# A change to a kernel

A Trainium2 kernel in raw Bass. Each change is traced through the code before it is run; then its result is given, and at the end why.

## The inputs

From the reference program:

~~~python
D_MODEL = 1024
BATCH = 1
SEQ = 256
DEPTH = 2
CHUNK = 64
N_META = 16
D_MIX = D_MODEL
D_POOL = D_MIX // 4
D_CONV = D_MIX // 4
D_RET = D_MIX - D_POOL - D_CONV
POOL_WINDOWS = (2, 4, 8, 16)
N_POOL_GROUPS = len(POOL_WINDOWS)
POOL_GROUP = D_POOL // N_POOL_GROUPS
CONV_WIDTH = 31
RET_HEADS = 4
RET_HEAD_DIM = D_RET // RET_HEADS
ROPE_BASE = 10000.0
D_FF = ((8 * D_MODEL // 3 + 63) // 64) * 64
D_IN = D_POOL + 2 * D_CONV + 4 * D_RET
DEEPNORM_ALPHA = (2.0 * DEPTH) ** 0.25
DEEPNORM_BETA = (8.0 * DEPTH) ** -0.25
LN_EPS = 1e-5
HEAD_DIM = 64
Q_BLOCK = 128
EPS = 1e-6
NEG_INF = -1e30
A_HEADS = 8
A_PATTERNS = ((128, 1), (512, 4), (2048, 16))
B_HEADS = 4
B_DK = 64
B_DV = 128
B_GATE_RANK = 16
B_GATE_TAU = 16.0
B_CHUNK = 64
C_HEADS = 8
C_KV_HEADS = 2
C_WINDOW = 128
D_HEADS = 8
D_Q_RANK = 384
D_KV_RANK = 256
D_NOPE = 64
D_ROPE = 32
D_V = 64
D_FF_2 = -(-8 * D_MODEL // (3 * 256)) * 256
L0_IN = sum(L0_IN_SIZES)
L0_MIX = A_HEADS * HEAD_DIM + B_HEADS * B_DV
def setup_inputs(seed=0):
    out = dict(first_inputs(seed))
    for name, value in second_inputs(seed + 1).items():
        if name != "x":
            out[name + "_2"] = value
    return out
def setup_inputs(seed=0):
    import zlib
    import numpy as np
    out = dict(_drawn_inputs(seed))
    spreads = {}
    factors = {'conv_db': 3.476,
     'conv_ln_b': 6.91,
     'norm_ffn_post_2': 3.329,
     'gla_norm_2': 3.473,
     'mla_q_norm_2': 8.0,
     'mla_kv_norm_2': 7.509}
    for name, (base, spread) in spreads.items():
        noise = np.random.default_rng([zlib.crc32(name.encode()), seed]).standard_normal(out[name].shape)
        drawn = base * np.exp(spread * noise) if base else spread * noise
        out[name] = __import__('jax').numpy.asarray(drawn.astype(out[name].dtype))
    for name, factor in factors.items():
        out[name] = (out[name] * factor).astype(out[name].dtype)
    return out
~~~

## The kernel

This version passes the check below. Parts that the changes do not touch are left out, as marked.

~~~python
from contextlib import ExitStack
import numpy as np
import concourse.bass as bass
from concourse import mybir
F32 = mybir.dt.float32
F32R = mybir.dt.float32r
I32 = mybir.dt.int32
ALU = mybir.AluOpType
ACT = mybir.ActivationFunctionType
AX = mybir.AxisListType
P = 128
D = 1024
KD = D // P
# ... lines 14 to 16 left out
LAYERS = 2
# ... lines 18 to 24 left out
UP_BLOCKS = 2 * KD
# ... lines 26 to 28 left out
IN_GROUPS = [2] * 10 + [1] * 2
OUT_CHUNKS = KD // 2
EVEN_GROUPS = [2] * 12 + [1]
# ... lines 32 to 37 left out
DEFER_UP, DEFER_IN = 4, 3
# ... lines 39 to 43 left out
class Seen:
    def __init__(self):
        self.n = {}
    def at(self, sem, ahead):
        return self.n.get(sem.name, 0) + ahead
    def skip(self, sem, by):
        self.n[sem.name] = self.n.get(sem.name, 0) + by
    def next(self, sem, by=1):
        self.skip(sem, by)
        return self.at(sem, 0)
class Stream:
# ... lines 55 to 60 left out
    def slot(self, ahead):
        return (self.c + ahead) % 2
def region(*spans):
    spans = [list(s) for s in spans]
    def take(size):
        size = -(-size // 32) * 32
        for s in spans:
            if s[1] - s[0] >= size:
                s[0] += size
                return s[0] - size
        raise AssertionError((size, spans))
    take.spans = spans
# ... lines 73 to 81 left out
def forward(nc, a):
    with ExitStack() as ctx:
# ... lines 84 to 156 left out
        q_ffn = place("q_ffn", [P, 2, 2, T], offset=ghi_at + 16 * T4)
        q_in = place("q_in", [P, 2, 2, T], offset=sig_at)
# ... lines 159 to 216 left out
        ps = [ctx.enter_context(nc.psum_tensor(f"bank{i}", [P, 512], F32)) for i in range(8)]
# ... lines 218 to 256 left out
        var_done = sem("var_done")
# ... lines 258 to 266 left out
        up_free = sem("up_free")
# ... lines 268 to 270 left out
        z_copied = sem("z_copied")
# ... lines 272 to 362 left out
        def same_banks(u, start):
            v = u - 1 if u <= start else u - 2
            return v if v >= 0 and unit_banks(v, start)[0] is unit_banks(u, start)[0] else None
# ... lines 366 to 370 left out
        def _(sp):
# ... lines 372 to 377 left out
            def load(src, blocks, ahead, pairs=0):
                slot = st.slot(ahead)
                sp.wait_ge(w_ready, st.value(ahead, pairs, 1))
                sp.dma_start(raw[:, slot, 0:blocks * P], src).then_inc(loaded[slot], 16)
            def ffn(i):
                for name, n, blocks in (("up_w", FT, UP_BLOCKS), ("down_w", KD, DOWN_BLOCKS)):
                    src = a[name].rearrange("f c p n -> (f c) p n")
                    ahead = 0
                    if i == 0 and name == "up_w":
                        half = UP_BLOCKS // 2 * P
# ... lines 388 to 399 left out
            for l in range(LAYERS):
                ffn(l * 2)
                straight([(a["in_w"][l, c, :, 0:n * KD * P], n * KD) for c, n in enumerate(IN_GROUPS)])
                straight([(a["out_w"][l, c], 2 * KD) for c in range(OUT_CHUNKS)])
                ffn(l * 2 + 1)
            straight([(a["even_w"][c, :, 0:n * KD * P], n * KD) for c, n in enumerate(EVEN_GROUPS)])
# ... lines 406 to 418 left out
        def _(pool):
# ... lines 420 to 426 left out
            def add_tiles(ready, source, n):
                for m in range(1, KD - 1):
                    pool.wait_ge(ready, seen.at(ready, m + 1))
# ... lines 430 to 434 left out
            def residual_sums(taken):
                pool.wait_ge(affine, seen.next(affine, KD))
                pool.wait_ge(m0_copied, seen.next(m0_copied))
                for k in range(taken, KD):
                    pool.tensor_tensor(h[:, k, :], h[:, k, :], m0[:], ALU.subtract).then_inc(hm_ready, 1)
                for k in range(1, KD):
                    pool.wait_ge(y_ready, seen.at(y_ready, k + 1))
                    if k > 1:
                        pool.wait_ge(acc_added, seen.next(acc_added))
                    pool.tensor_tensor(acc[:], acc[:] if k > 1 else y[:, 0, :], y[:, k, :], ALU.add)\
                        .then_inc(acc_added if k < KD - 1 else acc_ready, 1)
                    pool.wait_ge(squared, seen.at(squared, k + 1))
                    if k > 1:
                        pool.wait_ge(acc2_added, seen.next(acc2_added))
                    pool.tensor_tensor(acc2[:], acc2[:] if k > 1 else sqb[:, 0, :], sqb[:, k % 2, :], ALU.add)\
                        .then_inc(acc2_added if k < KD - 1 else acc2_ready, 1)
                seen.skip(y_ready, KD)
                seen.skip(squared, KD)
# ... lines 453 to 462 left out
            for l in range(LAYERS):
                residual_sums(1)
# ... lines 465 to 468 left out
                def product(i):
                    if i >= 3:
                        pool.wait_ge(conv_sum, seen.at(conv_sum, i - 1))
# ... lines 472 to 476 left out
                for i in range(1, TAPS):
                    if i + 1 < TAPS:
                        product(i + 1)
                    pool.wait_ge(conv_mul, seen.at(conv_mul, i))
                    pool.wait_ge(conv_sum, seen.at(conv_sum, i))
# ... lines 482 to 485 left out
                residual_sums(2)
                if l == LAYERS - 1:
# ... lines 488 to 492 left out
                residual_sums(1)
                if l < LAYERS - 1:
# ... lines 495 to 511 left out
        def _(pe):
            seen, st = Seen(), Stream()
            def mm3(out, w, x, first, last):
                pe.matmul(out, w[0], x[0], start=first, stop=False)
                pe.matmul(out, w[0], x[1], start=False, stop=False)
                return pe.matmul(out, w[1], x[0], start=False, stop=last)
            def wpair(slot, b, n=1):
                return w_hi[:, slot, b * P:(b + n) * P], w_lo[:, slot, b * P:(b + n) * P]
            def hpair(k, lo=0, n=T):
                return hs(h_hi, k, lo, n), hs(h_lo, k, lo, n)
# ... lines 522 to 534 left out
            def shift():
                pe.wait_ge(y0_ready, seen.at(y0_ready, 1))
                pe.matmul(ps[6][:, 0:T], ones[:], y[:, 0, :], start=True, stop=True).then_inc(m0_ready, 1)
            def residual_sums():
                pe.wait_ge(acc_ready, seen.next(acc_ready))
                pe.matmul(ps[6][:, 0:T], ones[:], acc[:], start=True, stop=True).then_inc(mean_ready, 1)
                pe.wait_ge(acc2_ready, seen.next(acc2_ready))
                pe.matmul(ps[7][:, 0:T], ones[:], acc2[:], start=True, stop=True).then_inc(var_ready, 1)
                seen.skip(squared, KD)
            def upair(k):
                return us(u_hi, k, 0, U), us(u_lo, k, 0, U)
            def first_chunk(tiles, banks, n, slot, half=False):
                for k in range(KD):
                    if half and k == KD // 2:
                        pe.wait_ge(w_ready, chunk_is_split(0))
                    pe.wait_ge(h_ready, seen.next(h_ready))
                    lasts = [mm3(bank[:, 0:n], wpair(slot, k * tiles + e), hpair(k, 0, n), k == 0, k == KD - 1)
                             for e, bank in zip(range(tiles), banks)]
# ... lines 553 to 564 stand in the diff
                    if prelude and c == 0:
# ... lines 566 to 575 stand in the diff
                        for e in range(2):
                            for k in range(KD):
                                last = mm3(ps[2 * j + e][:, 0:n], wpair(slot, 2 * k + e), hpair(k, 0, n),
                                           k == 0, k == KD - 1)
                    last.then_inc(chunk_used, 1)
                def down(i, j):
                    slot = st.slot(j)
                    pe.wait_ge(w_ready, chunk_is_split(j, i))
                    if not isinstance(i, int) or i:
                        pe.wait_ge(y_ready, seen.at(y_ready, i * 2 + (j - 1)))
                    if isinstance(i, int) and (i, j) == (0, 0):
                        pe.wait_ge(g_ready, seen.at(g_ready, FT - 2))
                    for k in range(FT):
                        if isinstance(i, int) and (i, j, k) == (0, 0, FT - 2):
                            pe.wait_ge(g_ready, seen.at(g_ready, FT))
                        last = mm3(ps[4 + j][:, 0:n], wpair(slot, k), (g_hi[:, k, 0:n], g_lo[:, k, 0:n]),
# ... lines 592 to 595 left out
                for c in range(shifted + 2):
                    up(c // 2, c % 2, c)
                with pe.Fori(shifted // 2 + 1, FT // 2) as i:
# ... lines 599 to 601 left out
                seen.skip(up_free, FT)
# ... lines 603 to 614 left out
            def project_first(tiles, n=T):
                if 0 in tiles:
                    pe.wait_ge(w_ready, chunk_is_split(0))
                for k in tiles:
                    pe.wait_ge(mix_ready, seen.next(mix_ready))
                    lasts = [mm3(ps[4 + e][:, 0:n], wpair(st.slot(0), e * KD + k),
                                 (g_hi[:, k, 0:n], g_lo[:, k, 0:n]), k == 0, k == KD - 1) for e in range(2)]
                if KD - 1 in tiles:
                    lasts[0].then_inc(tile_ready, 1)
                    lasts[1].then_inc(chunk_used, 1)
            def project_out(n=T):
                for c in range(1, OUT_CHUNKS):
                    pe.wait_ge(w_ready, chunk_is_split(c))
                    for e in range(2):
                        if n == T and c == 1:
                            pe.wait_ge(y0_ready, seen.at(y0_ready, e + 1))
                        else:
                            pe.wait_ge(y_ready, seen.at(y_ready, 2 * c + e - 1))
                        for k in range(KD):
                            last = mm3(ps[4 + e][:, 0:n], wpair(st.slot(c), e * KD + k),
# ... lines 635 to 640 left out
                    seen.skip(y_ready, KD)
                    seen.skip(y0_ready, 2)
                else:
# ... lines 644 to 673 stand in the diff
                    else:
                        for e in range(tiles):
                            bank_is_free(z)
                            if c == shifted:
                                last = lasts[e]
# ... lines 679 to 689 stand in the diff
                    between(c)
                st.c += len(sizes)
                pe.wait_ge(copied, seen.next(copied, z))
# ... lines 693 to 702 left out
            for l in range(LAYERS):
                ffn(T, DEFER_UP if l else 0, l == 0)
                in_tiles(IN_GROUPS, IN_ORDER, VALUES, [m for _, m in KTOK], 4, z_copied, T, lambda c: None, DEFER_IN)
# ... lines 706 to 720 left out
                def scores(hd):
                    for t, (lo, m) in enumerate(KTOK):
                        n = 3 * hd + t
                        if n >= 4:
                            pe.wait_ge(ret_p, seen.at(ret_p, n - 3))
                        pe.matmul(ps[n % 4][0:m, 0:T], kT[:, hd, lo:lo + m], qT[:, hd, :],
                                  start=True, stop=True).then_inc(ret_s, 1)
                def values(hd):
                    if hd >= 2:
                        pe.wait_ge(ret_oc, seen.at(ret_oc, hd - 1))
                    for t, (lo, m) in enumerate(KTOK):
                        pe.wait_ge(ret_p, seen.at(ret_p, 3 * hd + t + 1))
# ... lines 733 to 735 left out
                def mean(hd):
                    if hd == 0:
                        pe.wait_ge(small_done, seen.next(small_done, 2))
                    else:
                        pe.wait_ge(ret_cent, seen.at(ret_cent, hd))
                    pe.wait_ge(ret_oc, seen.at(ret_oc, hd + 1))
                    pe.matmul(ps[6][:, 0:T], ones[:], o_c[:, hd, :], start=True, stop=True).then_inc(ret_mean, 1)
                def variance(hd):
                    if hd:
                        pe.wait_ge(ret_std, seen.at(ret_std, hd))
                    pe.wait_ge(ret_sqd, seen.at(ret_sqd, hd + 1))
# ... lines 747 to 772 left out
            residual_sums()
            def attention(u, units, start, base, q, k, v, ready, v_ready):
                if u < units:
# ... lines 776 to 778 left out
                    if before is not None:
# ... lines 780 to 784 left out
                if 0 <= u - 3 < units:
# ... lines 786 to 790 left out
                    if before is not None:
# ... lines 792 to 798 left out
                if 0 <= u - 2 < units:
# ... lines 800 to 803 left out
                    if before is not None:
# ... lines 805 to 827 left out
            in_tiles(EVEN_GROUPS, EVEN_ORDER, EVEN_TOKEN, (P, P), 3, z2_copied, S, between)
# ... lines 829 to 902 left out
            for j in range(4):
                if j >= 2:
                    pe.wait_ge(kn_copied, j - 1)
                for k in range(2):
                    last = mm3(ps[j % 2][:, 0:S], wpair(st.slot(0), 8 * k + j), latent(3 + k, 0, S), k == 0, k == 1)
                last.then_inc(kn_ready, 1)
            step_cd(2)
            for t in range(2):
                for k in range(2):
                    last = mm3(ps[2 + t][:, 0:512], latent(3 + k, t * P, P), wpair(st.slot(0), 8 * k + 4, 4),
# ... lines 913 to 917 left out
            for c in range(2):
                pe.wait_ge(w_ready, chunk_is_split(1 + c))
                for e in range(4):
# ... lines 921 to 923 left out
                    for k in range(3):
                        last = mm3(ps[z % 4][:, 0:S], wpair(st.slot(1 + c), 3 * e + k), latent(k, 0, S),
# ... lines 926 to 945 left out
        def _(act):
            seen, st = Seen(), Stream()
            def split_next(blocks, pairs=0, ahead=1):
                if blocks:
                    slot = st.slot(ahead)
                    act.wait_ge(loaded[slot], st.loads(ahead, pairs))
                    act.wait_ge(chunk_used, st.value(ahead, pairs))
                    act.activation(w_hi[:, slot, 0:blocks * P], raw[:, slot, 0:blocks * P], ACT.Copy)\
                        .then_inc(w_hi_done, 1)
            def vcol(l, col):
                return vec[:, l, col:col + 1]
            def squares(source, ready, n):
                for k in range(KD):
                    if ready is not None:
# ... lines 960 to 965 left out
            def shifted_tile(l, i, k):
                act.wait_ge(y_ready, seen.next(y_ready))
                if (l, i) != LAST_NORM:
                    act.activation(us(u_hi, k, 0, T), y[:, k, :], ACT.Identity, scale=vcol(l, V_LN + 16 * i + k))\
                        .then_inc(u_hi_done, 1)
                if k == 0 and (l, i) != LAST_NORM:
                    gain = vec[:, l, V_LN + 16 * i:V_LN + 16 * i + KD]
                    bias = vec[:, l, V_LN + 16 * i + KD:V_LN + 16 * i + 2 * KD]
                    act.activation(ucol(u_hi, T), gain, ACT.Copy, scale=-1.0)
                    act.activation(ucol(u_hi, T + 1), bias, ACT.Copy).then_inc(gb_done, 1)
                if k >= 2:
                    act.wait_ge(acc2_added, seen.at(acc2_added, max(1, k - 2)))
                act.activation(sqb[:, k % 2, :], y[:, k, :], ACT.Square).then_inc(squared, 1)
            def residual_deviation():
                seen.skip(acc2_added, KD - 2)
                act.wait_ge(mu_ready, seen.next(mu_ready))
                act.activation(musq[:], mu[:], ACT.Square).then_inc(musq_ready, 1)
                seen.skip(var_ready, 1)
                act.wait_ge(var_done, seen.next(var_done))
                act.activation(std[:], musq[:], ACT.Sqrt, bias=eps[:, 2:3]).then_inc(std_ready, 1)
            def normed_tile(l, i, k):
                if k % 2 == 0:
                    act.wait_ge(t_ready, seen.next(t_ready))
                gain, bias = vcol(l, V_LN + 16 * i + k), vcol(l, V_LN + 16 * i + KD + k)
                act.activation(hs(h_hi, k), y[:, k, :], ACT.Identity, scale=gain, bias=bias)
                act.activation(h[:, k, :], y[:, k, :], ACT.Identity, scale=gain, bias=bias).then_inc(affine, 1)
# ... lines 992 to 997 left out
            def post_norm(early):
                split_next(early)
                deviation(S)
                seen.skip(normed, KD)
            def square_tile(m):
                act.wait_ge(y_ready, seen.at(y_ready, m + 1))
                f = bass.ds(m, 1)
                act.activation(sq[:, f, 0:S], y[:, f, 0:S], ACT.Square).then_inc(squared, 1)
            def ffn(after, n=T, l=None, i=None, norm=None):
                def silu(j, i, c):
                    act.wait_ge(chunk_used, st.value(j, i, 2))
                    if norm is not None and c in (DEFER_UP, DEFER_UP + 1):
                        act.wait_ge(g_hi_done, seen.at(g_hi_done, c - 1))
                    act.activation(sig[:, j, 0:n], ps[2 * j][:, 0:n], ACT.Silu).then_inc(silu_ready, 1)
                def deferred_silu(c):
                    act.wait_ge(q_ready, seen.next(q_ready))
                    if c >= 2:
                        act.wait_ge(g_hi_done, seen.at(g_hi_done, c - 1))
                    act.activation(sig[:, c % 2, :], q_ffn[:, c % 2, 0, :], ACT.Silu, bias=wgb[:, 2 * (c % 2), 1:2])\
# ... lines 1017 to 1025 stand in the diff
                        normed_tile(*norm, k)
                    split_next(UP_BLOCKS, 0, 4)
                    for k in range(6, KD):
                        normed_tile(*norm, k)
                    deferred_silu(2)
                    split_next(UP_BLOCKS, 0, 5)
                    deferred_silu(3)
                def up(i, j, last):
                    c = 2 * i + j if isinstance(i, int) else None
                    if norm is not None and c is not None and c < DEFER_UP:
# ... lines 1036 to 1038 left out
                    if c != (DEFER_UP if norm is not None else 0):
                        split_next(DOWN_BLOCKS if last else UP_BLOCKS, i, j + 1)
                    silu(j, i, c)
                pairs_of(act, FT, up, DEFER_UP + 2 if norm is not None else 2)
                st.c += FT
                seen.skip(g_hi_done, FT)
                if n == T:
                    for k in range(KD):
                        split_next(DOWN_BLOCKS if k + 1 < KD else after, 0, k + 1)
                        if k:
                            shifted_tile(l, i, k - 1)
                    st.c += KD
                    shifted_tile(l, i, KD - 1)
# ... lines 1052 to 1058 left out
            def tile_is_ready(ahead, e, tiles):
                if e == tiles - 1:
                    act.wait_ge(chunk_used, st.value(ahead, 0, 2))
                else:
# ... lines 1063 to 1083 stand in the diff
                act.activation(g_hi[:, k, 0:n], y[:, k, 0:n], ACT.Copy, scale=BRANCH_MIX if n == T else 1.0)\
                    .then_inc(mix_hi, 1)
            def project_out(n=T, l=None):
                for c in range(OUT_CHUNKS):
                    if c:
                        split_next(2 * KD if c + 1 < OUT_CHUNKS else UP_BLOCKS, 0, c + 1)
# ... lines 1090 to 1092 left out
                    elif c:
                        shifted_tile(l, 1, 2 * c - 2)
                        shifted_tile(l, 1, 2 * c - 1)
# ... lines 1096 to 1099 left out
                else:
                    shifted_tile(l, 1, KD - 2)
                    shifted_tile(l, 1, KD - 1)
# ... lines 1103 to 1113 left out
            for k in range(KD):
                if k in (0, 2):
                    lo, hi = k * UP_BLOCKS // 4 * P, (k + 2) * UP_BLOCKS // 4 * P
# ... lines 1117 to 1124 left out
            split_next(UP_BLOCKS, 0, 1)
            act.wait_ge(consts_loaded, 16 * 6)
            for l in range(LAYERS):
                ffn(IN_GROUPS[0] * KD, T, l, 0, (l - 1, 2) if l else None)
                split_next(IN_GROUPS[1] * KD, 0, 1)
                residual_deviation()
                def copy(z, bank):
                    if z < 2:
                        last = act.activation(xpad[:, z, 16:16 + T], bank[:, 0:T], ACT.Copy)
                    elif z < 4:
                        last = act.activation(ca[:, z - 2, :], bank[:, 0:T], ACT.Copy)
                    elif z < 6:
                        last = act.activation(cg[:, z - 4, :], bank[:, 0:T], ACT.Sigmoid)
                    elif z in QK:
                        i = z - QK[0]
                        if i >= 2:
                            act.wait_ge(rope_ready, seen.at(rope_ready, i - 1))
# ... lines 1142 to 1144 left out
                    elif z in VALUES:
# ... lines 1146 to 1154 left out
                    last.then_inc(z_copied, 1)
                def deferred_copy(c):
                    act.wait_ge(q_ready, seen.next(q_ready))
                    dst, fn = ((ca, ACT.Identity), (cg, ACT.Sigmoid), (xpad, ACT.Identity))[c]
                    for e in range(2):
                        out = dst[:, e, 16:16 + T] if dst is xpad else dst[:, e, :]
# ... lines 1161 to 1174 stand in the diff
                seen.skip(rope_ready, 2 * HEADS)
                for j in range(2):
                    act.wait_ge(pool_mixed, seen.next(pool_mixed))
# ... lines 1178 to 1196 left out
                for i in range(HEADS + 2):
                    if i < HEADS:
                        act.wait_ge(ret_cent, seen.at(ret_cent, i + 1))
# ... lines 1200 to 1210 left out
                split_next(UP_BLOCKS, 0, 1)
                residual_deviation()
                ffn(UP_BLOCKS if l + 1 < LAYERS else EVEN_GROUPS[0] * KD, T, l, 2, (l, 1))
                split_next(UP_BLOCKS if l + 1 < LAYERS else EVEN_GROUPS[1] * KD, 0, 1)
                residual_deviation()
            for k in range(KD):
                act.wait_ge(normed, seen.next(normed))
                act.activation(xk(k), y[:, k, META:T], ACT.Identity, bias=vcol(LAYERS - 1, V_LN + 40 + k))\
# ... lines 1219 to 1246 left out
            def copy(z, bank):
                if z < 4:
                    last = act.activation(qa[:, z, :], bank[:, 0:S], ACT.Copy, scale=EIGHTH)
                elif z < 8:
                    last = act.activation(ka[:, z - 4, :], bank[:, 0:S], ACT.Copy)
                elif z in EVEN_TOKEN:
                    dst, i = (va, z - 8) if z < 12 else (vb, z - 16)
                    if z % 2:
                        return
                    act.activation(dst[:, :, i * P:(i + 2) * P],
                                   bank[:, :].rearrange("p (t n) -> p t n", t=2), ACT.Copy).then_inc(z2_copied, 2)
                    return
                elif z < 14:
                    last = act.activation(qb[:, z - 12, :], bank[:, 0:S], ACT.Copy, scale=EIGHTH)
                elif z < 16:
                    last = act.activation(kb[:, z - 14, :], bank[:, 0:S], ACT.Copy)
                elif z < 24:
                    last = act.activation(rb[:, z - 20, :], bank[:, 0:S], ACT.Silu)
                else:
                    last = act.activation(gb[0:16, :], bank[0:16, 0:S], ACT.Copy)
                last.then_inc(z2_copied, 1)
# ... lines 1268 to 1286 left out
            in_tiles(EVEN_GROUPS, EVEN_ORDER, EVEN_TOKEN, 3, 2 * KD, copy, before)
# ... lines 1288 to 1305 left out
            post_norm(UP_BLOCKS)
# ... lines 1307 to 1311 left out
            def copy(z, bank):
                if z < 4:
                    last = act.activation(qc[:, z, :], bank[:, 0:S], ACT.Copy, scale=EIGHTH)
                elif z == 4:
                    for kv in range(2):
                        for e in range(2):
                            last = act.activation(kdup[64 * e:64 * e + 64, kv, :], bank[64 * kv:64 * kv + 64, 0:S],
                                                  ACT.Copy)
                elif z == 5:
                    last = act.activation(vc[:], bank[:, :].rearrange("p (t n) -> p t n", t=2)[:, :, P:2 * P],
                                          ACT.Copy)
                elif z < 11:
                    last = act.activation(cqkv[:, z - 6, :], bank[:, 0:S], ACT.Copy)
                else:
                    act.activation(rt[64:96, 0, :], bank[64:96, 0:S], ACT.Copy)
                    last = act.activation(rt[64:96, 1, :], bank[96:128, 0:S], ACT.Copy)
                last.then_inc(z2_copied, 1)
# ... lines 1329 to 1331 left out
            def before(c):
# ... lines 1333 to 1338 left out
                elif c == 4:
# ... lines 1340 to 1343 left out
                elif c == 5:
# ... lines 1345 to 1348 left out
            in_tiles(ODD_GROUPS, ODD_ORDER, (), 3, 16, copy, before)
# ... lines 1350 to 1394 left out
            post_norm(UP_BLOCKS)
# ... lines 1396 to 1403 left out
        def _(dve):
# ... lines 1405 to 1408 left out
            def split_next(blocks, pairs=0, ahead=1):
                if blocks:
                    slot = st.slot(ahead)
                    dve.wait_ge(w_hi_done, st.value(ahead, pairs, 1))
                    dve.tensor_tensor(w_lo[:, slot, 0:blocks * P], raw[:, slot, 0:blocks * P],
                                      w_hi[:, slot, 0:blocks * P].bitcast(F32), ALU.subtract).then_inc(w_ready, 1)
# ... lines 1415 to 1432 left out
            def shifted_tile(l, i, k):
                if (l, i) == LAST_NORM:
                    return
                gain = V_LN + 16 * i
                if k == 0:
                    dve.wait_ge(gb_done, seen.next(gb_done))
                    dve.scalar_tensor_tensor(ucol(u_lo, T), vec[:, l, gain:gain + KD], -1.0,
                                             ucol(u_hi, T).bitcast(F32), ALU.mult, ALU.subtract)
                    dve.tensor_tensor(ucol(u_lo, T + 1), vec[:, l, gain + KD:gain + 2 * KD],
                                      ucol(u_hi, T + 1).bitcast(F32), ALU.subtract)
# ... lines 1443 to 1451 stand in the diff
                    .then_inc(var_done, 1)
                dve.wait_ge(std_ready, seen.next(std_ready))
                dve.reciprocal(rstd[:], std[:]).then_inc(rstd_ready, 1)
                dve.wait_ge(mu_ready, seen.next(mu_ready))
                dve.wait_ge(rstd_ready, seen.next(rstd_ready))
            def deferred_norm(c, q, w, banks, free):
                dve.wait_ge(chunk_used, st.value(c, 0, 2))
                for e in range(2):
                    last = dve.tensor_copy(wgb[:, w + e, :], banks[e][:, T:T + 2])
                link(last)
                for e in range(2):
                    last = dve.scalar_tensor_tensor(q[:, e, :], mu[:], wgb[:, w + e, 0:1], banks[e][:, 0:T],
                                                    ALU.mult, ALU.add)
                if free:
                    last.then_inc(up_free, 1)
                    dve.wait_ge(up_free, seen.at(up_free, c + 1))
                else:
                    link(last)
                dve.tensor_tensor(q, q, both_tiles(rstd), ALU.mult).then_inc(q_ready, 1)
            def low_tile(k):
                dve.wait_ge(affine, seen.next(affine))
                dve.tensor_tensor(hs(h_lo, k), h[:, k, :], hs(h_hi, k).bitcast(F32), ALU.subtract)\
                    .then_inc(h_ready, 1)
# ... lines 1475 to 1487 left out
            def post_norm(col, early):
                split_next(early)
# ... lines 1490 to 1498 left out
            def ffn(after, n=T, l=None, i=None, deferred=False):
                def up(i, j, last):
                    c = 2 * i + j if isinstance(i, int) else None
                    if deferred and c is not None and c < DEFER_UP:
# ... lines 1503 to 1505 left out
                    if c != (DEFER_UP if deferred else 0):
                        split_next(DOWN_BLOCKS if last else UP_BLOCKS, i, j + 1)
                    dve.wait_ge(silu_ready, seen.at(silu_ready, i * 2 + (j + 1)))
                    dve.scalar_tensor_tensor(gf[:, j, 0:n], sig[:, j, 0:n], BRANCH_FFN if n == T else 1.0,
                                             ps[2 * j + 1][:, 0:n], ALU.mult, ALU.mult).then_inc(up_free, 1)
                    dve.wait_ge(up_free, seen.at(up_free, i * 2 + (j + 1)))
                    f = bass.ds(i * 2 + j, 1)
                    hi = g_hi[:, f, 0:n].rearrange("p a n -> p (a n)")
                    dve.tensor_copy(hi, gf[:, j, 0:n]).then_inc(g_hi_done, 1)
                    dve.wait_ge(g_hi_done, seen.at(g_hi_done, i * 2 + (j + 1)))
# ... lines 1516 to 1522 stand in the diff
                    dve.wait_ge(q_ready, seen.next(q_ready))
                    link(dve.scalar_tensor_tensor(gf[:, j, :], q_ffn[:, j, 1, :], wgb[:, 2 * j + 1, 1:2],
                                                  sig[:, j, :], ALU.add, ALU.mult))
                    dve.tensor_scalar(g_hi[:, c, :], gf[:, j, :], BRANCH_FFN, None, ALU.mult).then_inc(g_hi_done, 1)
                    dve.wait_ge(g_hi_done, seen.at(g_hi_done, c + 1))
# ... lines 1528 to 1552 stand in the diff
                    dve.wait_ge(chunk_used, st.value(j, i, 2))
                    copy_tile(bass.ds(i * 2 + j, 1), ps[4 + j])
                pairs_of(dve, FT, up, DEFER_UP + 2 if deferred else 2)
                for s in (silu_ready, up_free, g_hi_done):
                    seen.skip(s, FT)
                st.c += FT
                if n == T:
                    for k in range(KD):
# ... lines 1561 to 1563 left out
                        if k:
                            shifted_tile(l, i, k - 1)
                        dve.wait_ge(chunk_used, st.value(k, 0, 2))
                        take_tile(k, ps[4 + k % 2], 1)
                    shifted_tile(l, i, KD - 1)
# ... lines 1569 to 1571 left out
            def project_out(n=T, l=None):
                for c in range(OUT_CHUNKS):
                    if c:
                        split_next(2 * KD if c + 1 < OUT_CHUNKS else UP_BLOCKS, 0, c + 1)
                    if n == T and c == 1:
                        shift_tiles(2)
                    if n == T and c:
                        shifted_tile(l, 1, 2 * c - 2)
                        shifted_tile(l, 1, 2 * c - 1)
# ... lines 1581 to 1589 left out
                if n == T:
                    shifted_tile(l, 1, KD - 2)
                    shifted_tile(l, 1, KD - 1)
                st.c += OUT_CHUNKS
            def mix_split(tiles, n):
                for k in tiles:
# ... lines 1596 to 1601 left out
            dve.memset(eps[:, 2:3], LN_EPS / ALPHA ** 2).then_inc(up_free, 2)
            dve.memset(ones[:], 1.0).then_inc(consts_set, 1)
            seen.skip(up_free, 2)
# ... lines 1605 to 1619 left out
            for k in range(KD):
                if k in (0, 2):
                    lo, hi = k * UP_BLOCKS // 4 * P, (k + 2) * UP_BLOCKS // 4 * P
                    dve.wait_ge(half_hi if k == 0 else w_hi_done, 1)
                    dve.tensor_tensor(w_lo[:, 0, lo:hi], raw[:, 0, lo:hi], w_hi[:, 0, lo:hi].bitcast(F32),
                                      ALU.subtract).then_inc(half_ready if k == 0 else w_ready, 1)
                low_tile(k)
            split_next(UP_BLOCKS, 0, 1)
# ... lines 1628 to 1635 stand in the diff
                    W = 16 + T
                    src = xpad
                    for i, w in enumerate((1, 2, 4, 8)):
# ... lines 1639 to 1657 left out
                def rope(i):
                    dst = (qT if i < HEADS else kT)[:, i % HEADS, :]
                    dve.tensor_tensor(qk_raw[:, i % 2, :], qk_raw[:, i % 2, :], rope_cos[:], ALU.mult)
                    link(dve.tensor_tensor(qk_swap[:, i % 2, :], qk_swap[:, i % 2, :], rope_sin[:], ALU.mult))
                    dve.tensor_tensor(dst, qk_raw[:, i % 2, :], qk_swap[:, i % 2, :], ALU.add)\
# ... lines 1663 to 1683 stand in the diff
                pool_windows()
                z, tap = 6, 0
# ... lines 1686 to 1692 stand in the diff
                        rope(z - QK[0])
                        rope(z + 1 - QK[0])
                    for _ in range(2 if c < 7 else 4):
                        conv_tap(tap)
                        tap += 1
                    z += tiles
# ... lines 1699 to 1701 left out
                seen.skip(z_copied, 22)
                seen.skip(tile_ready, 8)
                st.c += len(IN_GROUPS)
# ... lines 1705 to 1712 left out
                for i in range(HEADS + 4):
# ... lines 1714 to 1736 left out
                            .then_inc(ret_done, 1)
                    if i == 2:
                        mix_split(range(4), T)
# ... lines 1740 to 1751 stand in the diff
            dve.wait_ge(musq_ready, seen.next(musq_ready))
            dve.scalar_tensor_tensor(musq[:], ps[7][:, 0:T], 1.0 / D, musq[:], ALU.mult, ALU.subtract)\
                .then_inc(var_done, 1)
# ... lines 1755 to 1759 left out
            for k in range(KD):
                dve.scalar_tensor_tensor(y[:, k, META:T], y[:, k, META:T], vcol(LAYERS - 1, V_LN + 32 + k),
# ... lines 1762 to 1778 left out
            def sloped(rel):
                def add(banks, b, t, j, keys):
                    for e in range(2):
                        last = dve.scalar_tensor_tensor(att_s[:, b, e, 1:1 + keys], rel[:, t, 0:keys],
                                                        2.0 ** -(2 * j + e + 1), banks[e][:, 0:keys],
# ... lines 1784 to 1786 left out
            def dilated(banks, b, t, j, keys):
                link(sloped(rel_a)(banks, b, t, j, keys))
# ... lines 1789 to 1792 left out
            def causal(banks, b, t, j, keys):
                for e in range(2):
                    last = dve.tensor_tensor(att_s[:, b, e, 1:1 + keys], banks[e][:, 0:keys],
# ... lines 1796 to 1812 left out
            def then(c):
# ... lines 1814 to 1823 left out
                elif c == 7:
# ... lines 1825 to 1833 left out
                elif c == 10:
# ... lines 1835 to 1844 left out
            in_stream(EVEN_GROUPS, 2 * KD, before, then)
# ... lines 1846 to 1877 left out
            post_norm(U_RMS + 8, UP_BLOCKS)
# ... lines 1879 to 1890 left out
            def then(c):
# ... lines 1892 to 1898 left out
                elif c == 4:
# ... lines 1900 to 1905 left out
                elif c == 5:
# ... lines 1907 to 1936 left out
            post_norm(U_RMS + 40, UP_BLOCKS)
# ... lines 1938 to 1948 left out
    seen = chunk[:, None] <= chunk[None, :]
# ... lines 1950 to 1992 left out
def in_chunks(w, groups, order):
    b = blocks(w)[list(order)]
# ... lines 1995 to 2000 left out
def up_layout(gate, up):
    f = FT * P
    g, u = blocks(padded(gate, D, f)), blocks(padded(up, D, f))
    return np.stack([g, u], axis=3).reshape(FT, P, UP_BLOCKS * P)
# ... lines 2005 to 2008 left out
def lay_out(i):
# ... lines 2010 to 2012 left out
    for l in range(LAYERS):
# ... lines 2014 to 2021 left out
    a["in_w"] = np.stack([in_chunks(i["w_in"][l], IN_GROUPS, IN_ORDER) for l in range(LAYERS)])
    outs = [i["w_out"][0], i["w_out"][1], i["ab_w_out_2"][0], i["cd_w_out_2"][0]]
    a["out_w"] = np.stack([tiles_to_chunks(w, 2) for w in outs])
    a["even_w"] = in_chunks(padded(i["ab_w_in_2"][0], D, 25 * P), EVEN_GROUPS, EVEN_ORDER)
# ... lines 2026 to 2085 left out
~~~

## The check

Each version is built for the chip and then run in the instruction-level simulator with its race detector on. The run must end, and the outputs must be finite and agree with the reference within bounds. A version can fail by a data race, a semaphore race, a deadlock, NaN or inf, wrong values, a read of memory that it has not written, or a refusal by the build. The simulator fills memory that was never written with NaN and refuses most reads of bytes that still belong to an earlier tile. The race detector takes semaphore waits and drains, with what follows from them, as order. Queue order serves between TensorE's matmuls and transposes, except in the row-tile case below; on another engine it does not order a compute instruction's write after an earlier compute instruction's read, whatever the distance. It also counts as data races, when nothing orders them, two engines on one PSUM bank and 32-partition quadrant, reads included; two matmuls from different row tiles of one tiling mode into one bank and quadrant; and two Pool instructions in which different Q7 cores both read or both write the same 16 partitions, the cores being counted from each operand's start partition. A wait on an engine's compute instruction covers its earlier compute instructions. Most reads of SBUF or PSUM bytes last written under another tensor's name are refused, padding included.

## Change 1, to the kernel above

~~~diff
--- before.py
+++ after.py
@@ -553,12 +553,14 @@
                 return lasts
             def shifted_tile(bank, slot, tiles, e, first):
                 for k in range(KD):
+                    if first and k == KD - 2:
+                        residual_sums()
                     if first:
                         pe.wait_ge(u_ready, seen.next(u_ready))
                     last = mm3(bank[:, 0:U], wpair(slot, k * tiles + e), upair(k), k == 0, k == KD - 1)
-                if first:
-                    residual_sums()
                 return last
+            def sums_are_read():
+                pe.wait_ge(var_done, seen.next(var_done))
             def ffn(n=T, shifted=0, prelude=False):
                 def up(i, j, c=None):
                     slot = st.slot(j)
@@ -566,10 +568,15 @@
                         pe.wait_ge(half_ready, 1)
                     else:
                         pe.wait_ge(w_ready, chunk_is_split(j, i))
-                    pe.wait_ge(up_free, seen.at(up_free, i * 2 + (j + 1)))
+                    if shifted and c in (shifted, shifted + 1):
+                        pe.wait_ge(up_free, seen.at(up_free, c - 1))
+                    elif not shifted or c is None:
+                        pe.wait_ge(up_free, seen.at(up_free, i * 2 + (j + 1)))
                     if c is not None and c < shifted:
+                        if c == 3:
+                            sums_are_read()
                         for e in range(2):
-                            last = shifted_tile(ps[2 * j + e], slot, 2, e, (c, e) == (0, 0))
+                            last = shifted_tile(ps[2 * c + e], slot, 2, e, (c, e) == (0, 0))
                     elif c == shifted:
                         last = first_chunk(2, ps[2 * j:2 * j + 2], n, slot, prelude)[-1]
                     else:
@@ -644,30 +651,37 @@
                     output_sum(n)
             def in_tiles(sizes, order, by_token, tokens, banks, copied, n, between, shifted=0):
                 z = 0
+                def bank(z):
+                    return ps[z if shifted and z < 8 else z % banks]
                 def bank_is_free(z):
-                    if z >= banks:
-                        pe.wait_ge(copied, seen.at(copied, z - banks + 1))
+                    if not shifted:
+                        if z >= banks:
+                            pe.wait_ge(copied, seen.at(copied, z - banks + 1))
+                    elif z >= 8:
+                        pe.wait_ge(copied, seen.at(copied, z - 7 if z < 12 else z - 3))
+                    elif z == 6:
+                        sums_are_read()
                 for c, tiles in enumerate(sizes):
                     pe.wait_ge(w_ready, chunk_is_split(c))
                     slot = st.slot(c)
                     if c < shifted:
                         for e in range(tiles):
                             bank_is_free(z)
-                            shifted_tile(ps[z % banks], slot, tiles, e, z == 0)\
+                            shifted_tile(bank(z), slot, tiles, e, z == 0)\
                                 .then_inc(chunk_used if e == tiles - 1 else tile_ready, 1)
                             z += 1
                         continue
                     if c == shifted:
                         for e in range(tiles):
                             bank_is_free(z + e)
-                        lasts = first_chunk(tiles, [ps[(z + e) % banks] for e in range(tiles)], n, slot)
+                        lasts = first_chunk(tiles, [bank(z + e) for e in range(tiles)], n, slot)
                     if order[z] in by_token:
                         for e in range(2):
                             bank_is_free(z + e)
                         for t, m in enumerate(tokens):
-                            bank, o = ps[(z + t // 2) % banks], (t % 2) * 2 * P
+                            out, o = bank(z + t // 2), (t % 2) * 2 * P
                             for k in range(KD):
-                                last = mm3(bank[0:m, o:o + 2 * P], hpair(k, t * P, m), wpair(slot, 2 * k, 2),
+                                last = mm3(out[0:m, o:o + 2 * P], hpair(k, t * P, m), wpair(slot, 2 * k, 2),
                                            k == 0, k == KD - 1)
                         last.then_inc(chunk_used, 1)
                         z += 2
@@ -679,11 +693,11 @@
                             elif e and order[z] in ODD_TOKEN and sizes is ODD_GROUPS:
                                 for t in range(2):
                                     for k in range(KD):
-                                        last = mm3(ps[z % banks][:, t * 2 * P:(t + 1) * 2 * P], hpair(k, t * P, P),
+                                        last = mm3(bank(z)[:, t * 2 * P:(t + 1) * 2 * P], hpair(k, t * P, P),
                                                    wpair(slot, 2 * k, 2), k == 0, k == KD - 1)
                             else:
                                 for k in range(KD):
-                                    last = mm3(ps[z % banks][:, 0:n], wpair(slot, k * tiles + e), hpair(k, 0, n),
+                                    last = mm3(bank(z)[:, 0:n], wpair(slot, k * tiles + e), hpair(k, 0, n),
                                                k == 0, k == KD - 1)
                             last.then_inc(chunk_used if e == tiles - 1 else tile_ready, 1)
                             z += 1
@@ -1017,9 +1031,11 @@
                         .then_inc(silu_ready, 1)
                 def deferred():
                     split_next(UP_BLOCKS, 0, 2)
+                    for k in range(2):
+                        normed_tile(*norm, k)
                     deferred_silu(0)
                     split_next(UP_BLOCKS, 0, 3)
-                    for k in range(4):
+                    for k in range(2, 4):
                         normed_tile(*norm, k)
                     deferred_silu(1)
                     for k in range(4, 6):
@@ -1063,21 +1079,23 @@
                     act.wait_ge(tile_ready, seen.next(tile_ready))
             def in_tiles(sizes, order, by_token, banks, after, copy, before=lambda c: None, shifted=0):
                 z = sum(sizes[:shifted])
+                def bank(z):
+                    return ps[z if shifted and z < 8 else z % banks]
                 for c, tiles in enumerate(sizes):
                     if c < shifted:
                         continue
-                    if c != shifted:
+                    if c and not (shifted and c <= shifted + 1):
                         split_next(sizes[c + 1] * KD if c + 1 < len(sizes) else after, 0, c + 1)
                     before(c)
                     if order[z] in by_token:
                         tile_is_ready(c, 1, 2)
-                        copy(order[z], ps[z % banks])
-                        copy(order[z + 1], ps[(z + 1) % banks])
+                        copy(order[z], bank(z))
+                        copy(order[z + 1], bank(z + 1))
                         z += 2
                         continue
                     for e in range(tiles):
                         tile_is_ready(c, e, tiles)
-                        copy(order[z], ps[z % banks])
+                        copy(order[z], bank(z))
                         z += 1
                 st.c += len(sizes)
             def mix_split(k, n):
@@ -1161,14 +1179,15 @@
                         act.activation(out, q_in[:, c % 2, e, :], fn, bias=wgb[:, 2 * c + e, 1:2])\
                             .then_inc(z_copied, 1)
                 split_next(2 * KD, 0, 2)
-                deferred_copy(0)
+                for k in range(2):
+                    normed_tile(l, 0, k)
                 split_next(2 * KD, 0, 3)
-                deferred_copy(1)
-                for k in range(5):
+                for k in range(2, KD):
                     normed_tile(l, 0, k)
                 split_next(2 * KD, 0, 4)
-                for k in range(5, KD):
-                    normed_tile(l, 0, k)
+                deferred_copy(0)
+                deferred_copy(1)
+                split_next(2 * KD, 0, 5)
                 deferred_copy(2)
                 seen.skip(tile_ready, 3)
                 in_tiles(IN_GROUPS, IN_ORDER, VALUES, 4, 2 * KD, copy, shifted=DEFER_IN)
@@ -1443,9 +1462,10 @@
                 dve.wait_ge(u_hi_done, seen.next(u_hi_done))
                 dve.scalar_tensor_tensor(us(u_lo, k, 0, T), y[:, k, :], vcol(l, gain + k),
                                          us(u_hi, k, 0, T).bitcast(F32), ALU.mult, ALU.subtract).then_inc(u_ready, 1)
-            def residual_deviation():
+            def residual_deviation(early):
                 dve.wait_ge(mean_ready, seen.next(mean_ready))
                 dve.tensor_scalar(mu[:], ps[6][:, 0:T], 1.0 / D, None, ALU.mult).then_inc(mu_ready, 1)
+                split_next(early, 0, 1)
                 dve.wait_ge(var_ready, seen.next(var_ready))
                 dve.wait_ge(musq_ready, seen.next(musq_ready))
                 dve.scalar_tensor_tensor(musq[:], ps[7][:, 0:T], 1.0 / D, musq[:], ALU.mult, ALU.subtract)\
@@ -1516,7 +1536,7 @@
                     dve.tensor_tensor(g_lo[:, f, 0:n].rearrange("p a n -> p (a n)"), gf[:, j, 0:n],
                                       hi.bitcast(F32), ALU.subtract).then_inc(g_ready, 1)
                 def take(c):
-                    deferred_norm(c, q_ffn[:, c % 2], 2 * (c % 2), ps[2 * (c % 2):2 * (c % 2) + 2], True)
+                    deferred_norm(c, q_ffn[:, c % 2], 2 * (c % 2), ps[2 * c:2 * c + 2], True)
                 def gated(c):
                     j = c % 2
                     dve.wait_ge(silu_ready, seen.at(silu_ready, c + 1))
@@ -1528,25 +1548,23 @@
                     dve.scalar_tensor_tensor(g_lo[:, c, :], gf[:, j, :], BRANCH_FFN, g_hi[:, c, :].bitcast(F32),
                                              ALU.mult, ALU.subtract).then_inc(g_ready, 1)
                 def first_chunks():
+                    split_next(UP_BLOCKS, 0, 2)
                     take(0)
-                    split_next(UP_BLOCKS, 0, 2)
-                    gated(0)
                     take(1)
                     split_next(UP_BLOCKS, 0, 3)
+                    gated(0)
                     low_tile(0)
                     low_tile(1)
-                    low_tile(2)
-                    low_tile(3)
+                    take(2)
+                    split_next(UP_BLOCKS, 0, 4)
+                    for k in range(2, 6):
+                        low_tile(k)
                     gated(1)
-                    take(2)
-                    low_tile(4)
-                    low_tile(5)
-                    split_next(UP_BLOCKS, 0, 4)
                     low_tile(6)
                     low_tile(7)
+                    split_next(UP_BLOCKS, 0, 5)
+                    take(3)
                     gated(2)
-                    take(3)
-                    split_next(UP_BLOCKS, 0, 5)
                     gated(3)
                 def down(i, j, last):
                     split_next(after if last else DOWN_BLOCKS, i, j + 1)
@@ -1628,8 +1646,7 @@
             dve.wait_ge(consts_loaded, 16 * 6)
             for l in range(LAYERS):
                 ffn(IN_GROUPS[0] * KD, T, l, 0, l > 0)
-                split_next(IN_GROUPS[1] * KD, 0, 1)
-                residual_deviation()
+                residual_deviation(IN_GROUPS[1] * KD)
                 dve.memset(xpad[:, :, 0:16], 0.0)
                 link(dve.memset(upad[:, :, 0:TAPS - 1], 0.0))
                 def pool_windows():
@@ -1663,21 +1680,22 @@
                         .then_inc(rope_ready, 1)
                 def take(c):
                     z = 2 * c
-                    deferred_norm(c, q_in[:, c % 2], 2 * c, [ps[(z + e) % 4] for e in range(2)], False)
+                    if c == 2:
+                        dve.wait_ge(z_copied, seen.at(z_copied, 2))
+                    deferred_norm(c, q_in[:, c % 2], 2 * c, ps[z:z + 2], False)
+                split_next(2 * KD, 0, 2)
                 take(0)
-                split_next(2 * KD, 0, 2)
                 take(1)
                 split_next(2 * KD, 0, 3)
                 dve.tensor_copy(taps[:, 0:TAPS], vec[:, l, V_DW + TAPS:V_DW + 2 * TAPS])
                 dve.tensor_copy(taps[:, TAPS:TAPS + 1], vcol(l, V_CDB + 1))
+                for k in range(KD):
+                    low_tile(k)
+                split_next(2 * KD, 0, 4)
+                take(2)
                 dve.wait_ge(z_copied, seen.at(z_copied, 4))
                 dve.tensor_tensor(upad[:, :, TAPS - 1:], ca[:], cg[:], ALU.mult).then_inc(conv_in, 1)
-                for k in range(5):
-                    low_tile(k)
-                take(2)
-                split_next(2 * KD, 0, 4)
-                for k in range(5, KD):
-                    low_tile(k)
+                split_next(2 * KD, 0, 5)
                 dve.wait_ge(conv_in, seen.next(conv_in))
                 seen.skip(q_ready, DEFER_IN)
                 dve.wait_ge(z_copied, seen.at(z_copied, 6))
@@ -1686,7 +1704,7 @@
                 for c, tiles in enumerate(IN_GROUPS):
                     if c < DEFER_IN:
                         continue
-                    if c > DEFER_IN:
+                    if c > DEFER_IN + 1:
                         split_next(IN_GROUPS[c + 1] * KD if c + 1 < len(IN_GROUPS) else 2 * KD, 0, c + 1)
                     if c < 7:
                         dve.wait_ge(z_copied, seen.at(z_copied, z + tiles))
@@ -1740,12 +1758,11 @@
                     if i >= 4:
                         mix_split((i,), T)
                 project_out(T, l)
-                split_next(UP_BLOCKS, 0, 1)
-                residual_deviation()
+                residual_deviation(UP_BLOCKS)
                 ffn(UP_BLOCKS if l + 1 < LAYERS else EVEN_GROUPS[0] * KD, T, l, 2, True)
-                split_next(UP_BLOCKS if l + 1 < LAYERS else EVEN_GROUPS[1] * KD, 0, 1)
                 if l + 1 < LAYERS:
-                    residual_deviation()
+                    residual_deviation(UP_BLOCKS)
+            split_next(EVEN_GROUPS[1] * KD, 0, 1)
             dve.wait_ge(mean_ready, seen.next(mean_ready))
             dve.tensor_scalar(mu[:], ps[6][:, 0:T], 1.0 / D, None, ALU.mult).then_inc(mu_ready, 1)
             dve.wait_ge(var_ready, seen.next(var_ready))
~~~

### Trace

1. The diff, hunk by hunk.
 - PE `shifted_tile`: `residual_sums()` (ps[6], ps[7], acc_ready, acc2_ready) moves from after the k loop to before k = 6. New `sums_are_read()` waits on var_done.
 - PE `up`: new up_free waits for c = shifted and shifted+1, none below shifted; c == 3 calls `sums_are_read()`; banks become ps[2c+e].
 - PE `in_tiles`: new `bank(z)`, and `bank_is_free` gets a shifted branch (copied, var_done); the bank expressions follow.
 - ACT `deferred`: two normed tiles move before `deferred_silu(0)`.
 - ACT `in_tiles`: `bank(z)`, and the split is skipped for shifted+1.
 - ACT layer body: normed tiles before the deferred copies; split 5 placed by hand.
 - DVE `residual_deviation(early)`: a weight split between mu and the variance.
 - DVE `take`/`first_chunks`: banks ps[2c], new order.
 - DVE layer body: `take(c)` reads ps[2c], waits on z_copied before c = 2; new order of splits and low tiles.
 - DVE calls of `residual_deviation` with the split as argument; the final one gets a separate split.

2. Moved sums. Does a wait for acc_ready before k = 6 close a cycle? Pool's acc_ready needs y_ready 8, m0_copied and the squares. DVE makes y tile 7 in `take_tile` of its down loop or of `project_out`, gated on chunk_used of chunks that PE has already issued. ACT's `shifted_tile(l, i, KD - 1)` squares it without needing PE's u matmuls. DVE's u_ready for 6 and 7 needs u_hi_done only. No cycle: PE writes ps[6] and ps[7], then takes u tiles 6 and 7.

3. Who reads ps[6] and ps[7], and when may they be reused? DVE reads ps[6] into mu, then ps[7] into musq with `.then_inc(var_done, 1)`. A wait on that later instruction covers the earlier one on the same engine, so one var_done wait orders both reads before a new matmul there. The `ffn` use, `if c == 3: sums_are_read()` before the e loop, emits one wait per deferred ffn, against one var_done per norm.

4. Banks of the deferred ffn chunks. c = 0, 1, 2, 3 take ps[0:2], ps[2:4], ps[4:6], ps[6:8]; DVE's `take(c)` reads ps[2c:2c+2], which matches. Chunk 4 (j = 0) goes to ps[0:2] and waits for up_free 3, chunk 5 goes to ps[2:4] and waits for up_free 4. `take(c)` increments up_free once on its final bank read, and another up_free comes from nowhere else in those trips. up_free 3 means takes 0 to 2 done, which covers take(0) and more. This closes.

5. Banks of `in_tiles` with shifted = 3 and sizes [2]*10 + [1]*2. z = 0..7 uses ps[z]. z = 8 uses ps[0] and waits for copied 1; z = 11 uses ps[3] and waits for copied 4; z = 12 uses ps[0], last used by z = 8, and waits for copied 9. Copies increment once per tile in order, so 9 means tile index 8 has been copied. The counts match. ACT's `bank(z)` has the same formula. Tiles 0 to 5 go through q_in: z_copied for them follows q_ready, which follows DVE's bank reads, so copied 1 implies tile 0's bank was read.

6. DVE/ACT order in the layer body. ACT needs no q_ready until all eight normed tiles are out; DVE does take(0), take(1), the taps, then low tiles 0 to 7 on affine. Then take(2) waits for z_copied 2, which `deferred_copy(0)` gives, and that needs only q_ready 1. ACT's split 5 waits for chunk_used of chunk 3, whose matmuls need h_ready 1 to 8 from those low tiles. Both engines get through, provided PE reaches chunk 3, and it does: chunks 0 to 2 need u_ready and not h_ready, besides w_ready and, in chunk 0, acc_ready and acc2_ready.

7. How many var_done waits does PE emit inside one `in_tiles`? `bank_is_free(6)` runs `pe.wait_ge(var_done, seen.next(var_done))`. `Seen.next` adds 1 to the count on every call; the old `seen.at` form did not. So the number of calls for z = 6 matters.

8. Trip c = 3, z = 6, tiles = 2. First `if c == shifted: for e in range(tiles): bank_is_free(z + e)` calls it for 6 and 7. The call for 6 reaches `elif z == 6`. At l = 0 the first ffn has shifted 0 and never called `sums_are_read`, so the count goes 0 → 1 and the wait is var_done >= 1. DVE supplies it in `residual_deviation` of norm (0,0).

9. After `first_chunk`, z is still 6. If order[6] is by token, `for e in range(2): bank_is_free(z + e)` calls it for 6 again. Otherwise the else branch runs `for e in range(tiles): bank_is_free(z)` at e = 0, before `if c == shifted: last = lasts[e]`. Either branch calls it with z = 6 a second time. The count goes 1 → 2, and PE queues a wait for var_done >= 2. No guard on the call skips it; these lines are all printed.

10. Can anything else raise var_done to 2 at that point? The printed increments are in DVE's `residual_deviation` and in the final norm, 1 each. ACT's own `seen.next(var_done)` once per norm confirms one per norm. The second increment belongs to norm (0,1), after DVE's `project_out(T, 0)`.

11. Does norm (0,1) depend on PE past the wait? DVE must pass var_ready for that norm, which comes from PE's `residual_sums()` inside the second ffn's `shifted_tile`. That is later in PE's stream than the wait. Long before it, chunk 4's matmuls stand behind the wait too: ACT's copy of z = 8 waits for tile_ready or chunk_used of chunk 4, and scores, values and project_out all need PE. Chunk 3's own increments are attached to matmuls already queued before the wait, so they fire, but nothing later does. PE waits for DVE's second norm, and DVE's second norm waits for PE.

12. Is the loop static? `for l in range(LAYERS)` and `enumerate(sizes)` are Python loops, so the wait values 1 and 2 are fixed constants and the cycle is present on every schedule.

13. Remaining places. The early split in `residual_deviation` waits only for w_hi_done, which ACT produces before its own residual_deviation, so no cycle. The region contents behind q_in, sig and the t tiles are in lines left out; the verdict does not rest on them.

14. Weighing: the bank and copy counts close, and no earlier stop was found. The doubled `seen.next(var_done)` at z = 6 in layer 0 is certain, and it should leave PE waiting for var_done 2 with only 1 ever reached, the other engines stalling behind it. The forecast is a hang.

Verdict before the run: it deadlocks (chance of passing: 3 in 100).

### Result

The version deadlocked.

~~~text
DeadlockException: Deadlock detected!
simulate(): machine quiescent with 21 timeline(s) still parked — deadlock:
  core 0 I-11331: parked on SemWait { wait: SyncWait { sync_type: semaphore, id: 156, ant_name: Some("z_copied"), wait_mode: sem_ge_imm, wait_value: Some(10), wait_reg: None }, receive_overhead_ns: 7 }
  core 0 I-2231: parked on SemWait { wait: SyncWait { sync_type: semaphore, id: 142, ant_name: Some("var_done"), wait_mode: sem_ge_imm, wait_value: Some(2), wait_reg: None }, receive_overhead_ns: 12 }
  core 0 I-232: parked on SemWait { wait: SyncWait { sync_type: semaphore, id: 103, ant_name: Some("w_ready"), wait_mode: sem_ge_imm, wait_value: Some(39), wait_reg: None }, receive_overhead_ns: 0 }
  core 0 I-863: parked on SemWait { wait: SyncWait { sync_type: semaphore, id: 128, ant_name: Some("m0_copied"), wait_mode: sem_ge_imm, wait_value: Some(2), wait_reg: None }, receive_overhead_ns: 35 }
[cut]
~~~

## Trying a fix

Steps 8 to 11 found this fault: var_done 2 is PE's repeated `seen.next(var_done)` at z = 6, z_copied 10 is chunk 4 awaited, m0_copied 2 the second norm. The repair needs one call per shifted `in_tiles`, before `first_chunk`; `bank_is_free` must stay repeatable.

~~~diff
--- before.py
+++ after.py
@@ -660,6 +660,4 @@
                     elif z >= 8:
                         pe.wait_ge(copied, seen.at(copied, z - 7 if z < 12 else z - 3))
-                    elif z == 6:
-                        sums_are_read()
                 for c, tiles in enumerate(sizes):
                     pe.wait_ge(w_ready, chunk_is_split(c))
@@ -673,4 +671,6 @@
                         continue
                     if c == shifted:
+                        if shifted:
+                            sums_are_read()
                         for e in range(tiles):
                             bank_is_free(z + e)
~~~

PE now waits once for var_done in each shifted `in_tiles` and once at c == 3 in each deferred `ffn`: counts 1 to 5, each raised by the norm just before. The wait still precedes the first new matmul into ps[6] and ps[7]. The unshifted calls are untouched. The remaining risk is the new order of copies and normed tiles, whose buffers rest partly on left-out placements and which the deadlock hid; the printed counts close. Chance of passing: 82 in 100.

The patched version passed the check.

The run confirms that one call of `sums_are_read()` per shifted `in_tiles` ends the deadlock and that the reordered copies, splits and banks pass in the simulator; the patched version was not run on a chip. The patch cures the fault. It keeps the surviving wait where the first one stood, before `first_chunk`, so it gives up no overlap and no part of the change. The printed code shows no other place to mend.

## Why change 1 failed

The rule comes from the code's own counting: `Seen.next` advances the expected value by `by`, 1 by default, at each call, so the calls up to a wait must not ask for more increments than can arrive without what stands behind that wait. `Seen.at` leaves the count alone and may be repeated.

Before the change `bank_is_free` used only `seen.at`, so its two calls for one tile asked for the same count. `in_tiles` also kept to banks 0 to 3 for these tiles, so it needed no wait for the sums.

A chip would hang too (not run): the Trainium skill's page "Debugging Trainium Hangs" names unsatisfiable semaphore waits as a cause of hangs.

The trace in hindsight. The forecast was right. Steps 7 to 9 decided it, and step 11 closed the cycle through norm (0,1).

Step 4 misreads one count. `dve.memset(eps[:, 2:3], LN_EPS / ALPHA ** 2).then_inc(up_free, 2)` gives two increments at the start, which DVE skips. PE likely does not, since its first two chunks pass on them; part of its code is left out. On that count up_free 3 means that take(0) is done, not takes 0 to 2, and up_free 4 means take(1). That is still enough, because chunk 4 reuses ps[0:2] and chunk 5 reuses ps[2:4].

The result settles the open choice in step 9 as to effect, since either branch makes the second call. Step 13 left the buffer placement behind `q_in` and `sig` open because those lines are left out; the patched version passed with that part unchanged, which settles it for the check.

To carry over. When a change puts a wait whose expected value advances on each call into a helper such as a bank-free test, count every call of that helper for the same tile, including a pre-loop over a first chunk, against the increments available before the waiting engine's own later work is needed.
